# A change to a kernel

A Trainium2 kernel in raw Bass. Each change is traced through the code before it is run; then its result is given, and at the end why.

## The inputs

From the reference program:

~~~python
D_MODEL = 1024
BATCH = 1
SEQ = 512
DEPTH = 1
DEC_BATCH = 8
DEC_SEQ = 1
PAST_LEN = 2048
PAGE_SIZE = 128
D_MIX = 2 * D_MODEL
D_ATTN = D_MIX // 2
D_SSM = D_MIX - D_ATTN
MLA_HEADS = 8
QK_NOPE = 128
QK_ROPE = 64
V_HEAD = D_ATTN // MLA_HEADS
Q_RANK = 384
KV_RANK = 256
ROPE_THETA = 10000.0
SOFTMAX_SCALE = (QK_NOPE + QK_ROPE) ** -0.5
SSD_HEADDIM = 64
SSD_HEADS = D_SSM // SSD_HEADDIM
SSD_GROUPS = 2
HEADS_PER_GROUP = SSD_HEADS // SSD_GROUPS
D_STATE = 128
CONV_W = 4
CONV_DIM = D_SSM + 2 * SSD_GROUPS * D_STATE
CHUNK = 128
Q_BLOCK = 128
EPS = 1e-6
NEG_BIG = -1e30
SPLIT_POINTS = (Q_RANK,
                Q_RANK + KV_RANK,
                Q_RANK + KV_RANK + QK_ROPE,
                Q_RANK + KV_RANK + QK_ROPE + D_ATTN,
                Q_RANK + KV_RANK + QK_ROPE + D_ATTN + D_SSM,
                Q_RANK + KV_RANK + QK_ROPE + D_ATTN + D_SSM + CONV_DIM)
D_IN_PROJ = SPLIT_POINTS[-1] + SSD_HEADS
kernel_name = 'hymba_mla_ssd_decode_step'
~~~

The reference program's inputs, by name, type and shape:

~~~text
x_prompt: float32 [1, 512, 1024]
x_sample: float32 [8, 1, 1024]
cache_ckv: float32 [1, 160, 128, 256]
cache_krope: float32 [1, 160, 128, 64]
state_conv: float32 [1, 8, 3, 1536]
state_ssm: float32 [1, 8, 16, 64, 128]
page_table: int32 [8, 16]
norm_pre: float32 [1, 1024]
w_in: float32 [1, 1024, 4304]
q_a_norm: float32 [1, 384]
w_q_b: float32 [1, 384, 1536]
kv_a_norm: float32 [1, 256]
w_uk: float32 [1, 256, 8, 128]
w_uv: float32 [1, 256, 8, 128]
conv_w: float32 [1, 4, 1536]
conv_b: float32 [1, 1536]
dt_bias: float32 [1, 16]
a_log: float32 [1, 16]
d_skip: float32 [1, 16]
ssm_norm: float32 [1, 1024]
w_out: float32 [1, 2048, 1024]
norm_post: float32 [1, 1024]
~~~

## The kernel

This version passes the check below. Parts that the changes do not touch are left out, as marked.

~~~python
import concourse.bass as bass
from concourse import mybir
from contextlib import ExitStack
F = mybir.dt.float32
R = mybir.dt.float32r
I32 = mybir.dt.int32
ALU = mybir.AluOpType
ACT = mybir.ActivationFunctionType
AX = mybir.AxisListType
P = 128
D = 1024
NT, NB = 512, 8
TT = NT + NB
HALF = TT // 2
KD = D // P
H, NOPE, ROPE, VH = 8, 128, 64, 128
QR, KVR = 384, 256
SH, HD, GR, NS = 16, 64, 2, 128
CH, NCH = 128, 4
XT = 12
PAST, PAGE = 2048, 128
NPAGE = PAST // PAGE
PHYS = 160
SCALE = (NOPE + ROPE) ** -0.5
EPS = 1e-6
NEG = -1e30
TILES = ([("qa", k) for k in range(3)] + [("c", k) for k in range(2)] + [("kd", 0)]
         + [("z", k) for k in range(4)] + [("x", k) for k in range(XT)] + [("z", k) for k in range(4, 16)])
ITEMS = ([("in", j) for j in range(10)] + [("qb", j) for j in range(6)] + [("in", j) for j in range(10, 34)]
         + [("out", m, k) for m in range(8) for k in range(2)])
NIN = 40
UNIT0, _u = [], 0
for _it in ITEMS:
    UNIT0.append(_u)
    _u += {"in": 2, "qb": 4, "out": 0 if _it[-1] == 0 else 2}[_it[0]]
UNIT0.append(_u)
NIN_UNITS = UNIT0[NIN]
PPS = 4
SPG = NPAGE // PPS
NSTEP = 2 * SPG
SLOT = [divmod(16 * 19 + 3 + 44 * n, 16) for n in range(NSTEP)]
TSLOT = [divmod(16 * 19 + 3 + 44 * n + 12, 16) for n in range(NSTEP)]
VSLOT = [divmod(16 * 19 + 3 + 44 * n + 18, 16) for n in range(NSTEP)]
C_PRE, C_QA, C_KV, C_CW, C_CB, C_D, C_SN, C_PN = 0, 8, 11, 13, 61, 73, 81, 89
NCOL = 97
M_ID, M_ONE, M_TRI, M_MQ, M_ML = range(5)
T_E0, T_E1, T_RQ, T_RK = range(4)
NORM_TILES = [8, 3, 2, 4, 4, 8]
NORM_WIDTH = [D, QR, KVR, 512, 512, D]
SQ0 = [sum(NORM_TILES[:i]) for i in range(7)]
SUMS = [7, 2, 1, 0, 0, 6]
SUM0 = [sum(SUMS[:i]) for i in range(7)]
INV0 = [0, 2, 4, 6, 7, 8]
SHARE = 6
TOT0 = [0, 2, 4, 6, 7, 9]
SAMPLE_SSD = [[0], [1], [2], [3], [4], [5, 6], [7], []]
(X_KR, X_DT, X_AC, X_ACT, X_CK, X_RQ, X_QL, X_SELF) = (1, 2, 3, 4, 5, 6, 10, 11)
ZT = {}
XI = {}
# ... lines 60 to 62 left out
TB = TT * 4
A_, B_, C_, D_, K_ = 0, 16 * TB, 32 * TB, 44 * TB, 56 * TB
F_ = K_ + 4 * TB
G_ = F_ + 24576
H_ = G_ + 36864
def build(nc, a):
    ctx = ExitStack()
    BASE = (nc.sbuf_base + 63) // 64 * 64
    def at(name, shape, dt, off):
        return nc.alloc_sbuf_tensor_at(name, shape, dt, offset=BASE + off).ap()
    def sem(name):
        return ctx.enter_context(nc.semaphore(name))
# ... lines 75 to 99 left out
    qn_lo = at("qn_lo", [P, 3, TT], R, C_ + 9 * TB)
    outp = at("outp", [P, 8, TT], F, C_)
    xraw = at("xraw", [P, KD, TT], F, D_)
    q = at("q", [P, XT, TT], F, D_)
    xres = at("xres", [P, KD, TT], F, D_)
    ckv = at("ckv", [P, 2, TT], F, K_)
    krz = [at("krz0", [P, TT], F, K_ + 2 * TB), at("krz1", [P, TT], F, K_ + 3 * TB)]
    w_raw = [at(f"w_raw{s}", [P, 1024], F, F_ + 4096 * s) for s in range(2)]
    w_hi = [at(f"w_hi{s}", [P, 1024], R, F_ + 8192 + 4096 * s) for s in range(2)]
    w_lo = [at(f"w_lo{s}", [P, 1024], R, F_ + 16384 + 4096 * s) for s in range(2)]
    bcs = at("bcs", [P, 4, NB, NS], F, F_)
    hring = at("hring", [P, 2, 8, NS], F, F_ + 16384)
    kpage = at("kpage", [P, 4, PPS, 320], F, G_)
    vpage = at("vpage", [P, 4, PPS, 256], F, G_ + 20480)
    dec = at("dec", [P, 6, NT], F, G_)
    cbt = at("cbt", [P, GR, NT], F, G_ + 12288)
    btok = at("btok", [P, NCH, GR, NS], F, G_ + 16384)
    st = at("st", [P, NCH, D], F, G_ + 20480)
    stS = at("stS", [P, XT, 3, NB], F, H_ + 5 * TB)
    cvs = at("cvs", [P, 2, XT, NB], F, H_ + 5 * TB + 1152)
    v = at("v", [P, NCH, H * VH], F, G_)
    kn = at("kn", [P, 2, NT], F, G_ + 16384)
    pr = at("pr", [P, 2, 1280], F, G_ + 20480)
    pt = at("pt", [P, 1280], F, G_ + 30720)
    r_pre = at("r_pre", [P, TT], F, H_)
    u = [at("u0", [P, TT], F, H_ + TB), at("u1", [P, TT], F, H_ + 2 * TB)]
    sq = [at("sq0", [P, TT], F, H_ + 3 * TB), at("sq1", [P, TT], F, H_ + 4 * TB)]
    xdte = [at("xdte0", [P, 512], F, H_ + 3 * TB), at("xdte1", [P, 512], F, H_ + 4 * TB)]
    sqs = at("sqs", [P, TT], F, H_ + 5 * TB)
    psm = at("psm", [P, PPS * P], F, H_ + 3 * TB)
    ptb = at("ptb", [P, PPS * P], F, H_ + 4 * TB)
    o_lat = at("o_lat", [P, KVR], F, H_ + 5 * TB)
    o = H_ + 6 * TB
    small = {}
    for name, shape in (("cm", [P, 5, P]), ("cols", [P, NCOL]), ("rows", [P, 2, SH]), ("qlp", [P, 2, NB, 32]),
                        ("qrl", [P, NB, 32]), ("qru", [P, NB, 32]), ("ckbc", [P, 2, KVR]), ("olT", [P, 2, 2, P]),
                        ("xlast", [P, XT, 11]), ("dtt", [P, 80]), ("nacum", [P, 64]), ("toend", [P, 64]),
                        ("ealast", [P, 64]), ("nmh", [P, 2, SPG + 1]), ("alpha", [P, NSTEP]), ("rs", [P, NSTEP]), ("lsum", [P, 2]), ("epsc", [P, 1]), ("nmx", [P, 8]),
                        ("rsum", [P, 8])):
        n = 4
# ... lines 140 to 157 left out
    ckbc, olT, xlast, dtt, nacum, toend, ealast = (small[k] for k in ("ckbc", "olT", "xlast", "dtt", "nacum", "toend", "ealast"))
    nmh, alpha, rs, lsum, epsc, nmx, rsum = (small[k] for k in ("nmh", "alpha", "rs", "lsum", "epsc", "nmx", "rsum"))
    def col(c):
        return cols[:, c:c + 1]
    pm = ctx.enter_context(nc.psum_tensor("pm", [P, 4, 512], F))
    px = ctx.enter_context(nc.psum_tensor("px", [P, 4, 512], F))
    ac_dram = nc.dram_tensor("ac_dram", [NCH, SH, CH], F, kind="Internal").ap()
    ds_dram = nc.dram_tensor("ds_dram", [2, SH, NB], F, kind="Internal").ap()
    bc_dram = nc.dram_tensor("bc_dram", [4 * NB, NS], F, kind="Internal").ap()
    s_const = sem("const_loaded")
    s_x = [sem(f"x_loaded{k}") for k in range(4)]
    s_wl = [sem(f"w_loaded{s}") for s in range(2)]
    s_uk = sem("w_ukT_loaded")
    s_pt = sem("page_table_loaded")
    s_kl, s_vl = sem("page_keys_loaded"), sem("page_values_loaded")
    s_out = sem("stored")
    s_acd, s_dsd, s_bcd = sem("acum_in_dram"), sem("dts_in_dram"), sem("bc_in_dram")
    s_ea, s_dx, s_bcs, s_sts = sem("ea_loaded"), sem("dx_loaded"), sem("bcs_loaded"), sem("conv_state_loaded")
    s_ssm, s_xr, s_cv = sem("final_state_stored"), sem("x_reloaded"), sem("conv_tail_stored")
    s_acb = [sem(f"acb_loaded{s}") for s in range(6)]
    s_hl = [sem(f"state_loaded{s}") for s in range(2)]
    s_hst = [sem(f"state_stored{s}") for s in range(2)]
    s_kv = [sem(f"w_uv_loaded{s}") for s in range(2)]
    a_xhi, a_whi, a_sq, a_rt = sem("xw_hi_done"), sem("w_hi_done"), sem("squares_done"), sem("roots_done")
    a_qhi, a_dt, a_silu, a_tap = sem("qn_hi_done"), sem("dt_exp_done"), sem("silu_done"), sem("conv_tap_done")
    a_prob, a_ptb, a_zs = sem("sample_prob_done"), sem("ptb_copied"), sem("z_silu_done")
    a_cvs, a_bct, a_cp, a_dx = sem("conv_sample_silu"), sem("bc_t_copied"), sem("b_cb_copied"), sem("dx_exp_done")
    a_ea, a_dec, a_h, a_mhi = sem("ea_done"), sem("decay_done"), sem("state_decayed"), sem("mix_hi_done")
# ... lines 186 to 207 left out
    halves = [slice(0, HALF), slice(HALF, TT)]
    def steps(i, r=None):
        return [n for n, (item, k) in enumerate(SLOT) if item == i and r in (None, k // 8)]
    def sums(i, r=None):
        return [n for n, (item, k) in enumerate(VSLOT) if item == i and r in (None, k // 8)]
    def quarters_of(h):
        todo = [(b, t) for b in (SAMPLE_SSD[h] if h < H else []) for t in range(8)]
        n = len(todo) // 4
        return [todo[n * k:n * k + n] for k in range(4)]
    def poff(qb):
        return P * qb * (qb + 1) // 2
    def toff(kb):
        return 512 * kb - P * kb * (kb - 1) // 2
    block = ctx.enter_context(nc.Block())
    @block.sync
    def _(sp):
        def load_item(i):
            it, s = ITEMS[i], i % 2
            if i >= 2:
                sp.wait_ge(v_wlo, i - 1)
            if it[0] == "in":
                sp.dma_start(w_raw[s], a["w_in"][it[1]]).then_inc(s_wl[s], 16)
            elif it[0] == "qb":
                sp.dma_start(w_raw[s][:, 0:768], a["w_qb"][it[1]]).then_inc(s_wl[s], 16)
            else:
                sp.dma_start(w_raw[s], a["w_out"][it[1], it[2]]).then_inc(s_wl[s], 16)
        def load_pages(what, n):
            g, p0 = n // SPG, PPS * (n % SPG)
            to, of, done, free = ((kpage, "cache_k", s_kl, p_sc), (vpage, "cache_v", s_vl, p_pn))[what]
            if n:
                sp.wait_ge(free, n)
            for j in range(4):
                for p in range(PPS):
                    at_ = (4 * g + j) * NPAGE + p0 + p
                    index = sp.value_load(ptab[0:1, at_:at_ + 1])
                    sp.dma_start(to[:, j, p, :], a[of][bass.ds(index, 1)].rearrange("a p n -> p (a n)")).then_inc(done, 16)
        sp.dma_start(cols, a["cols"]).then_inc(s_cols, 16)
        for k in range(4):
            sp.dma_start(xraw[:, 2 * k:2 * k + 2, :], a["xT"][:, 2 * k:2 * k + 2, :]).then_inc(s_x[k], 16)
            if k == 0:
                load_item(0)
        sp.dma_start(cm, a["cm"]).then_inc(s_const, 16)
        load_item(1)
        sp.dma_start(rows, a["rows"]).then_inc(s_rows, 16)
        sp.dma_start(rot, a["rot"]).then_inc(s_rot, 16)
        sp.dma_start(cosT, a["cosT"]).then_inc(s_rot, 16)
        sp.dma_start(sinT, a["sinT"]).then_inc(s_rot, 16)
        sp.dma_start(sel, a["sel"]).then_inc(s_rot, 16)
        sp.dma_start(ptab, a["ptab"]).then_inc(s_pt, 16)
        for i in range(NIN):
            if i + 2 < NIN:
                load_item(i + 2)
            if i == 4:
                sp.dma_start(w_ukT, a["w_ukT"]).then_inc(s_uk, 16)
            if i == 15:
                sp.wait_ge(v_dt, 5)
                sp.dma_start(ac_dram.rearrange("c h l -> (c h) l"), acT).then_inc(s_acd, 16)
                sp.dma_start(ds_dram.rearrange("k h b -> (k h) b"), dsT).then_inc(s_dsd, 16)
                sp.wait_ge(s_pt, 16)
            if i in (16, 17):
                load_pages(i - 16, 0)
            for n in steps(i - 1):
                if n + 1 < NSTEP:
                    load_pages(0, n + 1)
            for n in sums(i - 1):
                if n + 1 < NSTEP:
                    load_pages(1, n + 1)
        sp.wait_ge(p_pv, 2)
        sp.dma_start(stS, a["conv_state"]).then_inc(s_sts, 16)
        sp.dma_start(a["o_tail"], a["conv_tail"]).then_inc(s_cv, 16)
        sp.wait_ge(v_ck, 2)
        sp.dma_start(a["o_ckv"], ckv).then_inc(s_out, 16)
        sp.wait_ge(v_aux, X_CK)
        sp.dma_start(a["o_kr"], krz[0][0:ROPE, :]).then_inc(s_out, 16)
        sp.wait_ge(g_last, XT)
        sp.dma_start(a["o_xlast"], xlast).then_inc(s_out, 16)
        sp.wait_ge(p_acc, NIN_UNITS)
        sp.wait_ge(s_acd, 16)
        sp.wait_ge(s_dsd, 16)
        def load_dxs():
            for k in range(2):
                for hh in range(2):
                    sp.dma_start(dxs[64 * hh:64 * hh + 64, k, :, :],
                                 ds_dram[k].rearrange("(t u) b -> u t b", u=2)[hh].partition_broadcast(64)).then_inc(s_dx, 16)
        def load_state(b):
            if b >= 2:
                sp.wait_ge(s_hst[b % 2], 16 * (b // 2))
                sp.wait_ge(v_dot, 8 * (b - 1))
            sp.dma_start(hring[:, b % 2], a["ssm_state"][b]).then_inc(s_hl[b % 2], 16)
        def store_state(b):
            sp.wait_ge(g_h, 8 * b + 8)
            sp.dma_start(a["o_ssms"][b], hring[:, b % 2]).then_inc(s_hst[b % 2], 16)
        def load_acb(h):
            if h >= 6:
                sp.wait_ge(p_y, (h - 6) // 2 + 1)
            sp.dma_start(dec[:, h % 6, :].rearrange("p (c l) -> p c l", c=NCH),
                         ac_dram[:, h, :].partition_broadcast(P)).then_inc(s_acb[h % 6], 16)
# ... lines 305 to 350 left out
    def _(act):
        def hi(i):
            s, n = i % 2, 768 if ITEMS[i][0] == "qb" else 1024
            act.wait_ge(s_wl[s], 16 * (i // 2 + 1))
            if i >= 2 and ITEMS[i - 2][0] == "out" and ITEMS[i - 2][2] == 0:
                act.wait_ge(p_half, ITEMS[i - 2][1] + 1)
            elif i >= 2:
                act.wait_ge(p_acc, UNIT0[i - 1])
            act.activation(w_hi[s][:, 0:n], w_raw[s][:, 0:n], ACT.Copy).then_inc(a_whi, 1)
        def square(inst, j, src):
            n, width = SQ0[inst] + j, NT if inst in (3, 4) else TT
            if inst in (3, 4):
                act.wait_ge(p_st, 2 * NCH)
                if n - SQ0[3] >= 2:
                    act.wait_ge(p_sq, n - SQ0[3] - 1)
            else:
                if inst == 5:
                    act.wait_ge(p_sq, 8)
                need = SUM0[inst] + (max(j - 2, 1) if j >= 2 else 0)
                if need:
                    act.wait_ge(g_sq, need)
            dst = sq[n % 2][:, 0:width]
            if inst == 5:
                dst = dst.rearrange("p (h n) -> p h n", h=2)
            act.activation(dst, src, ACT.Square).then_inc(a_sq, 1)
        def root(inst, dst):
            for h in range(2):
                act.wait_ge(p_ss, (2 * inst if inst < 5 else 6) + h + 1)
                act.activation(dst[:, halves[h]], px[:, h, 0:HALF], ACT.Sqrt, bias=epsc, scale=1.0 / NORM_WIDTH[inst])\
                   .then_inc(a_rt, 1)
        def group_root(g, dst):
            act.wait_ge(p_tot, g + 1)
            act.activation(dst[:, 0:NT], px[:, g, :], ACT.Sqrt, bias=epsc, scale=1.0 / NORM_WIDTH[3 + g]).then_inc(a_rt, 1)
        def tap(t):
            act.wait_ge(v_ev, UNIT0[XI[t]] + 2)
            if t >= 2:
                act.wait_ge(a_silu, t - 1)
            act.activation(u[t % 2][:, 0:NT], xbc[:, t, 0:NT], ACT.Copy, scale=col(C_CW + 4 * t + 3)).then_inc(a_tap, 1)
        def silu_x(t):
            act.wait_ge(v_conv, t + 1)
            act.wait_ge(g_last, t + 1)
            act.activation(xbc[:, t, 0:NT], u[t % 2][:, 0:NT], ACT.Silu, bias=col(C_CB + t)).then_inc(a_silu, 1)
        def silu_z(t):
            act.wait_ge(v_ev, UNIT0[ZT[t]] + 2)
            act.activation(z[:, t, :], z[:, t, :], ACT.Silu).then_inc(a_zs, 1)
        def copy_ptb(n):
            act.wait_ge(p_tr, n + 1)
            if n:
                act.wait_ge(p_pn, n)
            act.activation(ptb, px[:, 2, :], ACT.Copy).then_inc(a_ptb, 1)
        def sample_exp(n):
            g, p = n // SPG, n % SPG
            act.wait_ge(v_smx, n + 1)
            act.activation(alpha[:, n:n + 1], nmh[:, g, p:p + 1], ACT.Exp, bias=nmh[:, g, p + 1:p + 2], scale=-1.0)\
               .then_inc(a_prob, 1)
            if n:
                act.wait_ge(p_tr, n)
            act.activation(psm, px[:, n % 2, :], ACT.Exp, bias=nmh[:, g, p + 1:p + 2],
                           accum_out=rs[:, n:n + 1]).then_inc(a_prob, 1)
        act.wait_ge(s_cols, 16)
        act.wait_ge(g_init, 7)
        for k in range(KD):
            act.wait_ge(s_x[k // 2], 16)
            act.activation(xw_hi[:, k, :], xraw[:, k, :], ACT.Copy, scale=col(C_PRE + k)).then_inc(a_xhi, 1)
            if k == 0:
                hi(0)
            square(0, k, xraw[:, k, :])
        hi(1)
        for i in range(NIN):
            for n in steps(i):
                sample_exp(n)
            for n in range(NSTEP):
                if TSLOT[n][0] == i:
                    copy_ptb(n)
            if i + 2 < NIN:
                hi(i + 2)
            if i == 0:
                root(0, r_pre)
            if i == 3:
                for k in range(3):
                    act.wait_ge(v_ev, 2 * k + 2)
                    square(1, k, first[:, k, :])
            if i == 5:
                root(1, r_q)
                for k in range(2):
                    act.wait_ge(v_ev, 2 * (3 + k) + 2)
                    square(2, k, first[:, 3 + k, :])
            if i == 6:
                root(2, r_kv)
                for k in range(3):
                    act.wait_ge(v_qa, k + 1)
                    act.activation(qn_hi[:, k, :], first[:, k, :], ACT.Copy, scale=col(C_QA + k)).then_inc(a_qhi, 1)
            if i == 10:
                act.wait_ge(v_dt, 1)
                act.activation(dtw[:, 3, :], dtw[:, 2, :], ACT.Exp).then_inc(a_dt, 1)
                act.wait_ge(s_rows, 16)
                act.activation(aexp, rows[:, 1, :], ACT.Exp).then_inc(a_dt, 1)
            if i == 12:
                act.wait_ge(v_dt, 4)
                act.activation(dtw[:, 3, 0:64], dtw[:, 1, 0:64], ACT.Exp).then_inc(a_dt, 1)
                act.activation(ealast, dtw[:, 2, 0:64], ACT.Exp).then_inc(a_dt, 1)
            if i == 17:
                for t in range(4):
# ... lines 454 to 470 left out
        for g in range(2):
            act.wait_ge(p_cb, g + 1)
            act.activation(cbt[:, g, :], px[:, 2 + g, :], ACT.Copy).then_inc(a_cp, 1)
        for t in range(12, 16):
            silu_z(t)
# ... lines 476 to 478 left out
        def decays(h):
            act.wait_ge(g_acm, h + 1)
            for c in range(NCH):
                act.activation(dec[:, h % 6, CH * c:CH * c + CH], dec[:, h % 6, CH * c:CH * c + CH], ACT.Exp,
                               bias=nacum[:, SH * c + h:SH * c + h + 1]).then_inc(a_dec, 1)
        def state_decay(b, t):
            if t == 0:
                act.wait_ge(s_hl[b % 2], 16 * (b // 2 + 1))
            act.activation(hring[:, b % 2, t, :], hring[:, b % 2, t, :], ACT.Copy, scale=dxs[:, 1, t, b:b + 1]).then_inc(a_h, 1)
        decays(0)
        decays(1)
        act.wait_ge(p_bct, 1)
        act.wait_ge(a_silu, XT)
        act.activation(u[1][0:32, 0:P], px[0:32, 2, 0:P], ACT.Copy).then_inc(a_bct, 1)
        act.wait_ge(s_ea, 16 * 6)
        act.activation(ea, ea, ACT.Exp).then_inc(a_ea, 1)
        act.wait_ge(s_dx, 64)
        act.activation(dxs[:, 1], dxs[:, 1], ACT.Exp).then_inc(a_dx, 1)
        def gated_square(t):
            act.wait_ge(g_gate, t + 1)
            square(3 + t // 4, t % 4, xbc[:, t, 0:NT])
# ... lines 500 to 508 left out
        for n in range(8):
            act.wait_ge(p_v, n + 1)
            act.activation(v[:, n % 4, 512 * (n // 4):512 * (n // 4) + 512], pm[:, n % 4, :], ACT.Copy).then_inc(a_v, 1)
        def copy_k(h):
            act.wait_ge(p_k, h + 1)
            if h >= 2:
                act.wait_ge(p_s, 4 * (h - 1))
            act.activation(kn[:, h % 2, :], pm[:, 0, :], ACT.Copy).then_inc(a_k, 1)
        def exps(h, b):
            act.wait_ge(v_m, 4 * h + b + 1)
            if h >= 2:
                act.wait_ge(p_pt, 4 * (h - 1))
            i0, n, k = poff(b), P * (b + 1), 4 * (h % 2) + b
            act.activation(pr[:, h % 2, i0:i0 + n], px[:, b, 0:n], ACT.Exp, bias=nmx[:, k:k + 1], accum_out=rsum[:, k:k + 1])\
               .then_inc(a_p, 1)
        def copy_pt(h, b):
            n_ = 4 * h + b
            act.wait_ge(p_pt, n_ + 1)
            if n_ >= 4:
                act.wait_ge(p_o, n_ - 3)
            act.activation(pt[:, toff(b):toff(b) + 512 - P * b], pm[:, 1 + b % 2, 0:512 - P * b], ACT.Copy).then_inc(a_pt, 1)
        def mix_high(h):
            act.wait_ge(v_mix, h + 1)
            act.activation(mix_hi[:, h, :], u[h % 2], ACT.Copy).then_inc(a_mhi, 1)
        copy_k(0)
        for h in range(H + 1):
# ... lines 535 to 537 left out
            for b in range(4):
# ... lines 539 to 543 left out
                if h < H:
                    exps(h, b)
                    if b == 2:
                        act.wait_ge(v_gm, h + 1)
                        act.activation(mix_hi[:, 8 + h, 0:NT], xbc[:, h, 0:NT], ACT.Copy).then_inc(a_shi, 1)
            if h + 1 < H:
                copy_k(h + 1)
# ... lines 551 to 558 left out
        act.wait_ge(p_tot, 3)
        act.activation(r_pre[:, 0:GR * NB], px[:, 0, 0:GR * NB], ACT.Sqrt, bias=epsc, scale=1.0 / 512).then_inc(a_rt, 1)
        act.wait_ge(v_sn, 1)
        act.activation(mix_hi[:, 8:16, NT:TT], gs, ACT.Copy).then_inc(a_mhi, 1)
        for i in range(NIN, len(ITEMS)):
            if i + 2 < len(ITEMS):
# ... lines 565 to 570 left out
    def _(dve):
        order = [0]
        def link(ins):
            order[0] += 1
            ins.then_inc(v_order, 1)
            dve.wait_ge(v_order, order[0])
        def lo(i):
            s, n = i % 2, 768 if ITEMS[i][0] == "qb" else 1024
            dve.wait_ge(a_whi, i + 1)
            dve.tensor_tensor(w_lo[s][:, 0:n], w_raw[s][:, 0:n], w_hi[s][:, 0:n].bitcast(F), ALU.subtract)\
               .then_inc(v_wlo, 1)
# ... lines 582 to 601 left out
        def inverse(inst, r, parts=(0, 1)):
            for h in (0,) if inst in (3, 4) else parts:
                x = r[:, 0:NT] if inst in (3, 4) else r[:, halves[h]]
                dve.wait_ge(a_rt, TOT0[inst] + h + 1)
                dve.reciprocal(x, x).then_inc(v_r, 1)
                dve.wait_ge(v_r, INV0[inst] + h + 1)
        def rope_k():
            for h in range(2):
                dve.wait_ge(p_aux, X_KR)
                dve.wait_ge(s_rot, 64)
                for src, tab, dst in ((px[:, h, 0:HALF], cosT, sq[0]), (px[:, 2 + h, 0:HALF], sinT, sq[1])):
                    last = dve.tensor_tensor(dst[:, halves[h]], src, tab[:, halves[h]], ALU.mult)
                    if (h, tab) != (1, sinT):
                        link(last)
            last.then_inc(v_aux, 1)
            dve.wait_ge(v_aux, X_KR)
            link(dve.tensor_tensor(krz[0][0:64, :], sq[0][0:64, :], sq[1][0:64, :], ALU.add))
            link(dve.tensor_tensor(krz[1][64:128, :], sq[0][64:128, :], sq[1][64:128, :], ALU.add))
        def rope_q(r):
            dve.wait_ge(p_aux, X_RQ + r)
            for h in range(2):
                last = dve.tensor_tensor(sq[0][:, halves[h]], px[:, 2 * (r % 2) + h, 0:HALF], sinT[:, halves[h]], ALU.mult)
                if h == 0:
                    link(last)
            last.then_inc(v_aux, 1)
            dve.wait_ge(v_aux, X_RQ + r)
            link(dve.tensor_tensor(q[:, 8 + r, :], q[:, 8 + r, :], cosT, ALU.mult))
            dve.tensor_tensor(q[:, 8 + r, :], q[:, 8 + r, :], sq[0], ALU.add).then_inc(v_rq, 1)
            dve.wait_ge(v_rq, r + 1)
        def conv(t):
            dve.wait_ge(a_tap, t + 1)
            b = u[t % 2]
            for s in range(1, 4):
                last = dve.scalar_tensor_tensor(b[:, s:NT], xbc[:, t, 0:NT - s], col(C_CW + 4 * t + 3 - s), b[:, s:NT],
                                                ALU.mult, ALU.add)
                if s < 3:
                    link(last)
            last.then_inc(v_conv, 1)
        def sample_max(n):
            g, p = n // SPG, n % SPG
            dve.wait_ge(p_sc, n + 1)
            link(dve.tensor_reduce(nmx[:, 0:1], px[:, n % 2, :], AX.X, ALU.max, negate=True))
            if p:
                dve.wait_ge(v_smx, n)
            dve.tensor_tensor(nmh[:, g, p + 1:p + 2], nmh[:, g, p:p + 1], nmx[:, 0:1], ALU.min).then_inc(v_smx, 1)
        def sample_sum(n):
            g = n // SPG
            own = lsum[:, g:g + 1]
            dve.wait_ge(a_prob, 2 * n + 2)
            if n:
                dve.wait_ge(v_upd, n)
            link(dve.scalar_tensor_tensor(own, own, alpha[:, n:n + 1], rs[:, n:n + 1], ALU.mult, ALU.add))
            dve.wait_ge(p_pn, n + 1)
            dve.scalar_tensor_tensor(ckbc[:, g, :], ckbc[:, g, :], alpha[:, n:n + 1], px[:, 3, 0:KVR], ALU.mult, ALU.add)\
               .then_inc(v_upd, 1)
            if n % SPG == SPG - 1:
                link(dve.reciprocal(nmx[:, 3:4], own))
                dve.wait_ge(v_upd, n + 1)
                dve.tensor_scalar(o_lat, ckbc[:, g, :], nmx[:, 3:4], None, ALU.mult).then_inc(v_ol, 1)
        def sample_out_t(g):
            dve.wait_ge(p_pv, g + 1)
            dve.tensor_copy(olT[:, :, g, :], px[:, 2, KVR:2 * KVR].rearrange("p (r n) -> p r n", r=2)).then_inc(v_ol, 1)
# ... lines 664 to 671 left out
        for i in range(NIN):
# ... lines 673 to 750 left out
            if i == 18:
                dve.wait_ge(p_aux, X_SELF)
                dve.tensor_scalar(nmh[:, :, 0], px[:, 2, 0:2], -1.0, None, ALU.mult).then_inc(v_aux, 1)
                dve.wait_ge(v_aux, X_SELF)
            for t in range(XT):
# ... lines 756 to 760 left out
        def sample_conv():
            dve.wait_ge(s_sts, 16)
            link(dve.tensor_tensor(cvs[:, 0], xbc[:, :, NT:TT], taps[:, :, 3:4].to_broadcast(new), ALU.mult))
            for k in range(3):
                link(dve.tensor_tensor(cvs[:, 1], stS[:, :, k, :], taps[:, :, k:k + 1].to_broadcast(new), ALU.mult))
                link(dve.tensor_tensor(cvs[:, 0], cvs[:, 0], cvs[:, 1], ALU.add))
            dve.tensor_tensor(cvs[:, 0], cvs[:, 0], cols[:, C_CB:C_CB + XT].unsqueeze(2).to_broadcast(new), ALU.add)\
               .then_inc(v_cs, 1)
        def head_wide(x, c, g):
            return x[:, SH * c + 8 * g:SH * c + 8 * g + 8].unsqueeze(2).to_broadcast([P, 8, HD])
        def wide(x):
            return x.rearrange("p (h e) -> p h e", e=HD)
        def scaled_x(n):
            c, g = n // 2, n % 2
            dve.wait_ge(p_x, n + 1)
            dve.tensor_tensor(wide(xdt[:, c, 512 * g:512 * g + 512]), wide(pm[:, n % 4, :]), head_wide(dtt, c, g), ALU.mult)\
               .then_inc(v_xdt, 1)
        def state(n):
            c, g = n // 2, n % 2
            cs = slice(512 * g, 512 * g + 512)
            if c:
                link(dve.tensor_tensor(wide(u[0][:, 0:512]), wide(st[:, c - 1, cs]), head_wide(ealast, c, g), ALU.mult))
            dve.wait_ge(p_st, n + 1)
            if c:
                dve.tensor_tensor(st[:, c, cs], u[0][:, 0:512], px[:, n % 2, :], ALU.add).then_inc(v_st, 1)
            else:
                dve.tensor_copy(st[:, c, cs], px[:, n % 2, :]).then_inc(v_st, 1)
            dve.wait_ge(v_st, n + 1)
# ... lines 789 to 795 left out
        def head(h):
            dve.wait_ge(a_dec, NCH * (h + 1))
            dve.wait_ge(a_cp, 4)
            dve.tensor_tensor(dec[:, h % 6, :], dec[:, h % 6, :], cbt[:, h // 8, :], ALU.mult).then_inc(v_dm, 1)
        def y_pair(t):
            dve.wait_ge(p_y, t + 1)
            dve.wait_ge(a_ea, 1)
            k = 2 * t % 4
            link(dve.scalar_tensor_tensor(xbc[:, t, 0:NT], xbc[:, t, 0:NT], col(C_D + t), pm[:, k, :], ALU.mult, ALU.add))
            link(dve.tensor_tensor(u[0][:, CH:NT], pm[:, k + 1, CH:NT], ea[:, t, :], ALU.mult))
            dve.tensor_tensor(xbc[:, t, CH:NT], xbc[:, t, CH:NT], u[0][:, CH:NT], ALU.add).then_inc(v_y, 1)
        def sample_dot(b, t):
            dve.wait_ge(s_bcs, 16)
            if 8 * b + t >= 4:
                dot((8 * b + t - 4) // 8, (t - 4) % 8)
        def dot(b, t):
            dve.wait_ge(g_h, 8 * b + t + 1)
            if 8 * b + t:
                dve.wait_ge(v_dot, 8 * b + t)
            dve.tensor_tensor_reduce(out=prod, in0=hring[:, b % 2, t, :], in1=bcs[:, 2 + t // 4, b, :],
                                     scale=1.0, scalar=0.0, op0=ALU.mult, op1=ALU.add,
                                     accum_out=ys[:, t, b:b + 1]).then_inc(v_dot, 1)
# ... lines 818 to 833 left out
        def mask_max(h, b):
            dve.wait_ge(p_s, 4 * h + b + 1)
            link(dve.tensor_tensor(px[:, b, P * b:P * b + P], px[:, b, P * b:P * b + P], cm[:, M_MQ, :], ALU.add))
            dve.tensor_reduce(nmx[:, 4 * (h % 2) + b:4 * (h % 2) + b + 1], px[:, b, 0:P * (b + 1)], AX.X, ALU.max,
                              negate=True).then_inc(v_m, 1)
        def mix_low(h):
            dve.wait_ge(a_mhi, h + 1)
            dve.tensor_tensor(mix_lo[:, h, :], u[h % 2], mix_hi[:, h, :].bitcast(F), ALU.subtract).then_inc(v_mlo, 1)
        for h in range(H + 1):
            quarters = quarters_of(h)
            def inverse_sum(b):
                dve.wait_ge(a_p, 4 * h + b + 1)
                k = 4 * (h % 2) + b
                dve.reciprocal(rsum[:, k:k + 1], rsum[:, k:k + 1]).then_inc(v_rs, 1)
# ... lines 848 to 876 left out
            if h == H - 1:
# ... lines 878 to 881 left out
                link(dve.tensor_tensor(gq, gs, gs, ALU.mult))
                dve.tensor_reduce(gsum, gq.rearrange("p (g t) b -> p g b t", g=GR), AX.X, ALU.add).then_inc(v_gs, 1)
                for s in range(2):
                    dve.wait_ge(s_hst[s], 64)
# ... lines 886 to 929 left out
        def total(inst):
            for j in range(SUMS[inst]):
                pool.wait_ge(a_sq, SQ0[inst] + j + 2)
                if j == 0 and inst:
                    pool.wait_ge(p_ss, 2 * inst if inst < 5 else 6)
                if SUM0[inst] + j:
                    pool.wait_ge(g_sq, SUM0[inst] + j)
                first_in = sq[SQ0[inst] % 2] if j == 0 else sqs
                pool.tensor_tensor(sqs, first_in, sq[(SQ0[inst] + j + 1) % 2], ALU.add).then_inc(g_sq, 1)
# ... lines 939 to 943 left out
        def masked(h):
            pool.wait_ge(s_acb[h % 6], 16 * (h // 6 + 1))
            x = dec[:, h % 6, :].rearrange("p (c l) -> p c l", c=NCH)
            pool.tensor_tensor(x, x, cm[:, M_ML:M_ML + 1, :].to_broadcast([P, NCH, CH]), ALU.add).then_inc(g_acm, 1)
# ... lines 948 to 994 left out
    def _(pe):
        def three(out, wl, wh, xl, xh, start, stop):
            pe.matmul(out, wl, xh, start=start, stop=False)
            pe.matmul(out, wh, xl, start=False, stop=False)
            return pe.matmul(out, wh, xh, start=False, stop=stop)
        def project(i):
# ... lines 1001 to 1005 left out
            for r in range(UNIT0[i + 1] - UNIT0[i]):
# ... lines 1007 to 1011 left out
                for k in range(nk):
# ... lines 1013 to 1019 left out
                    if (i, r, k) == (1, 0, 3):
                        norm_total(0)
                    if 8 * r + k in place:
                        score(place[8 * r + k])
                    if (i, 8 * r + k) in TSLOT:
                        prob_t(TSLOT.index((i, 8 * r + k)))
                    if (i, 8 * r + k) in VSLOT:
                        values(VSLOT.index((i, 8 * r + k)))
                        if VSLOT.index((i, 8 * r + k)) == SPG:
                            o_lat_t(0)
        def norm_total(inst):
            pe.wait_ge(s_const, 16)
            pe.wait_ge(g_sq, SUM0[inst + 1])
            if inst:
                pe.wait_ge(a_rt, TOT0[inst])
            for h in range(2):
                if inst == 5:
                    pe.wait_ge(a_sq, SQ0[6])
                    pe.matmul(px[:, h, 0:HALF], cm[:, M_ONE, :], sq[(SQ0[6] - 1) % 2][:, halves[h]], start=True, stop=False)
                pe.matmul(px[:, h, 0:HALF], cm[:, M_ONE, :], sqs[:, halves[h]], start=inst != 5, stop=True).then_inc(p_ss, 1)
        def score(n):
            g = n // SPG
            if n == 0:
                pe.wait_ge(v_aux, X_SELF)
            if n >= 2:
                pe.wait_ge(a_prob, 2 * n - 2)
            pe.wait_ge(s_kl, 256 * (n + 1))
            out = px[:, n % 2, :].rearrange("p (a k) -> p a k", a=PPS)
            for op in range(4):
                for j in range(4):
                    b, js = 4 * g + j, slice(32 * j, 32 * j + 32)
                    w = (qlp[:, 0, b, :], qlp[:, 1, b, :], qrl[:, b, :], qru[:, b, :])[op]
                    x = kpage[:, j, :, (0, 128, 256, 256)[op]:(128, 256, 320, 320)[op]]
                    half = slice((0, 0, 0, 64)[op], (128, 128, 64, 128)[op])
                    last = pe.matmul(out[js, :, half], w, x, start=op == 0, stop=op == 3)
            last.then_inc(p_sc, 1)
        def prob_t(n):
            pe.wait_ge(a_prob, 2 * n + 2)
            if n:
                pe.wait_ge(a_ptb, n)
            if n == SPG + 1:
                pe.wait_ge(v_ol, 2)
            for p in range(PPS):
                last = pe.transpose(px[:, 2, P * p:P * p + P], psm[:, P * p:P * p + P], cm[:, M_ID, :])
            last.then_inc(p_tr, 1)
        def values(n):
            pe.wait_ge(a_ptb, n + 1)
            pe.wait_ge(s_vl, 256 * (n + 1))
            if n:
                pe.wait_ge(v_upd, n)
            for p in range(PPS):
                for j in range(4):
                    last = pe.matmul(px[32 * j:32 * j + 32, 3, 0:KVR], ptb[:, P * p + 32 * j:P * p + 32 * j + 32],
                                     vpage[:, j, p, :], start=p == 0, stop=p == PPS - 1)
            last.then_inc(p_pn, 1)
        def o_lat_t(g):
            pe.wait_ge(v_ol, 2 * g + 1)
            for r in range(2):
                last = pe.transpose(px[:, 2, KVR + P * r:KVR + P * r + P], o_lat[:, P * r:P * r + P], cm[:, M_ID, :])
            last.then_inc(p_pv, 1)
        def extras(i):
            if i == 5:
                norm_total(1)
            if i == 6:
                norm_total(2)
            if i == 7:
                pe.wait_ge(s_rot, 64)
                pe.wait_ge(a_rt, 6)
                for h in range(2):
                    pe.matmul(px[:, h, 0:HALF], rot[:, T_E1, :], first[:, 5, halves[h]], start=True, stop=True)
                    last = pe.matmul(px[:, 2 + h, 0:HALF], rot[:, T_RK, :], first[:, 5, halves[h]], start=True, stop=True)
                last.then_inc(p_aux, 1)
            if i == 10:
# ... lines 1093 to 1096 left out
            if i == 12:
                pe.wait_ge(v_dt, 2)
                pe.matmul(px[:, 1, 0:64], cm[:, M_TRI, :], dtw[:, 5, 0:64], start=True, stop=True)
                pe.matmul(px[:, 1, 64:128], cm[:, M_ONE, :], dtw[:, 5, 0:64], start=True, stop=True).then_inc(p_aux, 1)
            if i == 13:
                pe.wait_ge(v_dt, 4)
# ... lines 1103 to 1107 left out
            if i == 14:
                pe.wait_ge(v_aux, X_ACT)
                for g in range(2):
                    last = pe.matmul(px[:, 1, KVR * g:KVR * g + KVR], sel[:, g, :], cktok, start=True, stop=True)
                last.then_inc(p_aux, 1)
            if i in (15, 16):
# ... lines 1114 to 1143 left out
        pe.wait_ge(v_ol, 3)
        pe.wait_ge(a_ptb, NSTEP)
        pe.wait_ge(a_silu, XT)
        for k in range(2):
# ... lines 1148 to 1158 left out
        def xs_t(n):
            c, g = n // 2, n % 2
            pe.wait_ge(v_ev, NIN_UNITS)
            if n >= 4:
                pe.wait_ge(v_xdt, n - 3)
            for k in range(4):
                last = pe.transpose(pm[:, n % 4, P * k:P * k + P], xbc[:, 4 * g + k, CH * c:CH * c + CH], cm[:, M_ID, :])
            last.then_inc(p_x, 1)
        def state(n):
            c, g = n // 2, n % 2
            pe.wait_ge(a_cp, 2)
            pe.wait_ge(g_xe, n + 1)
            if n >= 2:
                pe.wait_ge(v_st, n - 1)
            pe.matmul(px[:, n % 2, :], btok[:, c, g, :], xdte[n % 2][:, :], start=True, stop=True).then_inc(p_st, 1)
        xs_t(0)
        xs_t(1)
# ... lines 1176 to 1182 left out
        def square_sum(t):
            pe.wait_ge(a_sq, SQ0[3] + t + 1)
            last = pe.matmul(px[:, t // 4, :], cm[:, M_ONE, :], sq[(SQ0[3] + t) % 2][:, 0:NT], start=t % 4 == 0, stop=t % 4 == 3)
            last.then_inc(p_sq, 1)
            if t % 4 == 3:
                pe.wait_ge(p_sq, t + 1)
                pe.nop().then_inc(p_tot, 1)
# ... lines 1190 to 1226 left out
        last.then_inc(p_os, 1)
        def keys(h):
            if h:
                pe.wait_ge(a_k, h)
            else:
                pe.wait_ge(a_v, 8)
                pe.wait_ge(s_uk, 32)
            for r in range(2):
                last = pe.matmul(pm[:, 0, :], w_uk[:, h, r, :], ckv[:, r, 0:NT], start=r == 0, stop=r == 1)
            last.then_inc(p_k, 1)
        def scores(h):
            pe.wait_ge(a_k, h + 1)
            for b in range(4):
                n = P * (b + 1)
                if h:
                    pe.wait_ge(a_p, 4 * (h - 1) + b + 1)
                pe.matmul(px[:, b, 0:n], q[:, h, P * b:P * b + P], kn[:, h % 2, 0:n], start=True, stop=False)
                pe.matmul(px[:, b, 0:n], q[:, 8 + h // 2, P * b:P * b + P], krz[h % 2][:, 0:n], start=False, stop=True)\
                  .then_inc(p_s, 1)
        def probs_t(h, kb):
            n = 4 * h + kb
            if n >= 2:
                pe.wait_ge(a_pt, n - 1)
            for qb in range(kb, 4):
                pe.wait_ge(g_n, 4 * h + qb + 1)
                i0 = poff(qb) + P * kb
                last = pe.transpose(pm[:, 1 + kb % 2, P * (qb - kb):P * (qb - kb) + P], pr[:, h % 2, i0:i0 + P], cm[:, M_ID, :])
            last.then_inc(p_pt, 1)
        def outs(h, kb):
            pe.wait_ge(a_pt, 4 * h + kb + 1)
            if kb == 0:
                if h:
                    pe.wait_ge(v_mix, h)
            pe.matmul(pm[:, 3, P * kb:NT], v[:, kb, VH * h:VH * h + VH], pt[:, toff(kb):toff(kb) + NT - P * kb],
                      start=kb == 0, stop=kb == 3).then_inc(p_o, 1)
# ... lines 1262 to 1280 left out
        pe.wait_ge(a_p, 4 * H)
        pe.matmul(px[:, 0, 0:GR * NB], cm[:, M_ONE, :], gsum.rearrange("p g b -> p (g b)"), start=True, stop=True).then_inc(p_tot, 1)
        pe.wait_ge(v_mlo, 15)
        pe.wait_ge(v_mix, H)
# ... lines 1285 to 1306 left out
def laid_out(x_prompt, x_sample, cache_ckv, cache_krope, state_conv, state_ssm, page_table, norm_pre, w_in,
# ... lines 1308 to 1312 left out
    def tiles(m):
        return m.reshape(-1, P, m.shape[-1]).transpose(1, 0, 2)
# ... lines 1315 to 1328 left out
    def columns(vec):
        return vec.reshape(-1, P).T
# ... lines 1331 to 1361 left out
    out["cosT"] = np.tile(np.cos(ang), (4, 1)).astype(f)
    out["sinT"] = np.tile(np.sin(ang), (4, 1)).astype(f)
# ... lines 1364 to 1369 left out
OUTS = {"o_y": (P, 8, TT), "o_ckv": (P, 2, TT), "o_kr": (ROPE, TT), "o_xlast": (P, XT, 11), "o_tail": (NB, 2, 1536),
        "o_ssm": (NS, D), "o_ssms": (NB, P, 8, NS)}
def kernel(**inputs):
# ... lines 1373 to 1378 left out
    a = {k: nc.dram_tensor(f"in_{k}", x.shape, mybir.dt.from_np(x.dtype), kind="ExternalInput").ap()
         for k, x in arrays.items()}
    for k, shape in OUTS.items():
        a[k] = nc.dram_tensor(k, shape, F, kind="ExternalOutput").ap()
    build(nc, a).close()
    got = run_bass_kernel_spmd(nc, [{f"in_{k}": x for k, x in arrays.items()}], core_ids=[0]).results[0]
    def rows_of(x):
        return x.transpose(2, 1, 0).reshape(x.shape[2], -1)
# ... lines 1387 to 1394 left out
~~~

## The check

Each version is built for the chip and then run in the instruction-level simulator with its race detector on. The run must end, and the outputs must be finite and agree with the reference within bounds. A version can fail by a data race, a semaphore race, a deadlock, NaN or inf, wrong values, a read of memory that it has not written, or a refusal by the build. The simulator fills memory that was never written with NaN and refuses most reads of bytes that still belong to an earlier tile. The race detector takes semaphore waits and drains, with what follows from them, as order. Queue order serves between TensorE's matmuls and transposes, except in the row-tile case below; on another engine it does not order a compute instruction's write after an earlier compute instruction's read, whatever the distance. It also counts as data races, when nothing orders them, two engines on one PSUM bank and 32-partition quadrant, reads included; two matmuls from different row tiles of one tiling mode into one bank and quadrant; and two Pool instructions in which different Q7 cores both read or both write the same 16 partitions, the cores being counted from each operand's start partition. A wait on an engine's compute instruction covers its earlier compute instructions. Most reads of SBUF or PSUM bytes last written under another tensor's name are refused, padding included.

## Change 1, to the kernel above

~~~diff
--- before.py
+++ after.py
@@ -35,12 +35,12 @@
     _u += {"in": 2, "qb": 4, "out": 0 if _it[-1] == 0 else 2}[_it[0]]
 UNIT0.append(_u)
 NIN_UNITS = UNIT0[NIN]
-PPS = 4
+PPS = 2
 SPG = NPAGE // PPS
 NSTEP = 2 * SPG
-SLOT = [divmod(16 * 19 + 3 + 44 * n, 16) for n in range(NSTEP)]
-TSLOT = [divmod(16 * 19 + 3 + 44 * n + 12, 16) for n in range(NSTEP)]
-VSLOT = [divmod(16 * 19 + 3 + 44 * n + 18, 16) for n in range(NSTEP)]
+SLOT = [divmod(16 * 19 + 3 + 22 * n, 16) for n in range(NSTEP)]
+TSLOT = [divmod(16 * 19 + 3 + 22 * n + 12, 16) for n in range(NSTEP)]
+VSLOT = [divmod(16 * 19 + 3 + 22 * n + 18, 16) for n in range(NSTEP)]
 C_PRE, C_QA, C_KV, C_CW, C_CB, C_D, C_SN, C_PN = 0, 8, 11, 13, 61, 73, 81, 89
 NCOL = 97
 M_ID, M_ONE, M_TRI, M_MQ, M_ML = range(5)
@@ -109,8 +109,8 @@
     w_lo = [at(f"w_lo{s}", [P, 1024], R, F_ + 16384 + 4096 * s) for s in range(2)]
     bcs = at("bcs", [P, 4, NB, NS], F, F_)
     hring = at("hring", [P, 2, 8, NS], F, F_ + 16384)
-    kpage = at("kpage", [P, 4, PPS, 320], F, G_)
-    vpage = at("vpage", [P, 4, PPS, 256], F, G_ + 20480)
+    kpage = at("kpage", [P, 2, 4, PPS, 320], F, G_)
+    vpage = at("vpage", [P, 2, 4, PPS, 256], F, G_ + 20480)
     dec = at("dec", [P, 6, NT], F, G_)
     cbt = at("cbt", [P, GR, NT], F, G_ + 12288)
     btok = at("btok", [P, NCH, GR, NS], F, G_ + 16384)
@@ -169,7 +169,7 @@
     s_wl = [sem(f"w_loaded{s}") for s in range(2)]
     s_uk = sem("w_ukT_loaded")
     s_pt = sem("page_table_loaded")
-    s_kl, s_vl = sem("page_keys_loaded"), sem("page_values_loaded")
+    s_kl, s_vl = [[sem(f"page_{w}_loaded{s}") for s in range(2)] for w in ("keys", "values")]
     s_out = sem("stored")
     s_acd, s_dsd, s_bcd = sem("acum_in_dram"), sem("dts_in_dram"), sem("bc_in_dram")
     s_ea, s_dx, s_bcs, s_sts = sem("ea_loaded"), sem("dx_loaded"), sem("bcs_loaded"), sem("conv_state_loaded")
@@ -234,13 +234,13 @@
         def load_pages(what, n):
             g, p0 = n // SPG, PPS * (n % SPG)
             to, of, done, free = ((kpage, "cache_k", s_kl, p_sc), (vpage, "cache_v", s_vl, p_pn))[what]
-            if n:
-                sp.wait_ge(free, n)
+            if n >= 2:
+                sp.wait_ge(free, n - 1)
             for j in range(4):
                 for p in range(PPS):
                     at_ = (4 * g + j) * NPAGE + p0 + p
                     index = sp.value_load(ptab[0:1, at_:at_ + 1])
-                    sp.dma_start(to[:, j, p, :], a[of][bass.ds(index, 1)].rearrange("a p n -> p (a n)")).then_inc(done, 16)
+                    sp.dma_start(to[:, n % 2, j, p, :], a[of][bass.ds(index, 1)].rearrange("a p n -> p (a n)")).then_inc(done[n % 2], 16)
         sp.dma_start(cols, a["cols"]).then_inc(s_cols, 16)
         for k in range(4):
             sp.dma_start(xraw[:, 2 * k:2 * k + 2, :], a["xT"][:, 2 * k:2 * k + 2, :]).then_inc(s_x[k], 16)
@@ -264,14 +264,16 @@
                 sp.dma_start(ac_dram.rearrange("c h l -> (c h) l"), acT).then_inc(s_acd, 16)
                 sp.dma_start(ds_dram.rearrange("k h b -> (k h) b"), dsT).then_inc(s_dsd, 16)
                 sp.wait_ge(s_pt, 16)
-            if i in (16, 17):
-                load_pages(i - 16, 0)
+            if i in (15, 16, 17):
+                for what in range(2):
+                    if i < 17:
+                        load_pages(what, i - 15)
             for n in steps(i - 1):
-                if n + 1 < NSTEP:
-                    load_pages(0, n + 1)
+                if n + 2 < NSTEP:
+                    load_pages(0, n + 2)
             for n in sums(i - 1):
-                if n + 1 < NSTEP:
-                    load_pages(1, n + 1)
+                if n + 2 < NSTEP:
+                    load_pages(1, n + 2)
         sp.wait_ge(p_pv, 2)
         sp.dma_start(stS, a["conv_state"]).then_inc(s_sts, 16)
         sp.dma_start(a["o_tail"], a["conv_tail"]).then_inc(s_cv, 16)
@@ -397,7 +399,7 @@
             act.wait_ge(p_tr, n + 1)
             if n:
                 act.wait_ge(p_pn, n)
-            act.activation(ptb, px[:, 2, :], ACT.Copy).then_inc(a_ptb, 1)
+            act.activation(ptb, px[:, 2, 0:PPS * P], ACT.Copy).then_inc(a_ptb, 1)
         def sample_exp(n):
             g, p = n // SPG, n % SPG
             act.wait_ge(v_smx, n + 1)
@@ -405,7 +407,7 @@
                .then_inc(a_prob, 1)
             if n:
                 act.wait_ge(p_tr, n)
-            act.activation(psm, px[:, n % 2, :], ACT.Exp, bias=nmh[:, g, p + 1:p + 2],
+            act.activation(psm, px[:, n % 2, 0:PPS * P], ACT.Exp, bias=nmh[:, g, p + 1:p + 2],
                            accum_out=rs[:, n:n + 1]).then_inc(a_prob, 1)
         act.wait_ge(s_cols, 16)
         act.wait_ge(g_init, 7)
@@ -640,7 +642,7 @@
         def sample_max(n):
             g, p = n // SPG, n % SPG
             dve.wait_ge(p_sc, n + 1)
-            link(dve.tensor_reduce(nmx[:, 0:1], px[:, n % 2, :], AX.X, ALU.max, negate=True))
+            link(dve.tensor_reduce(nmx[:, 0:1], px[:, n % 2, 0:PPS * P], AX.X, ALU.max, negate=True))
             if p:
                 dve.wait_ge(v_smx, n)
             dve.tensor_tensor(nmh[:, g, p + 1:p + 2], nmh[:, g, p:p + 1], nmx[:, 0:1], ALU.min).then_inc(v_smx, 1)
@@ -1043,13 +1045,13 @@
                 pe.wait_ge(v_aux, X_SELF)
             if n >= 2:
                 pe.wait_ge(a_prob, 2 * n - 2)
-            pe.wait_ge(s_kl, 256 * (n + 1))
-            out = px[:, n % 2, :].rearrange("p (a k) -> p a k", a=PPS)
+            pe.wait_ge(s_kl[n % 2], 64 * PPS * (n // 2 + 1))
+            out = px[:, n % 2, 0:PPS * P].rearrange("p (a k) -> p a k", a=PPS)
             for op in range(4):
                 for j in range(4):
                     b, js = 4 * g + j, slice(32 * j, 32 * j + 32)
                     w = (qlp[:, 0, b, :], qlp[:, 1, b, :], qrl[:, b, :], qru[:, b, :])[op]
-                    x = kpage[:, j, :, (0, 128, 256, 256)[op]:(128, 256, 320, 320)[op]]
+                    x = kpage[:, n % 2, j, :, (0, 128, 256, 256)[op]:(128, 256, 320, 320)[op]]
                     half = slice((0, 0, 0, 64)[op], (128, 128, 64, 128)[op])
                     last = pe.matmul(out[js, :, half], w, x, start=op == 0, stop=op == 3)
             last.then_inc(p_sc, 1)
@@ -1064,13 +1066,13 @@
             last.then_inc(p_tr, 1)
         def values(n):
             pe.wait_ge(a_ptb, n + 1)
-            pe.wait_ge(s_vl, 256 * (n + 1))
+            pe.wait_ge(s_vl[n % 2], 64 * PPS * (n // 2 + 1))
             if n:
                 pe.wait_ge(v_upd, n)
             for p in range(PPS):
                 for j in range(4):
                     last = pe.matmul(px[32 * j:32 * j + 32, 3, 0:KVR], ptb[:, P * p + 32 * j:P * p + 32 * j + 32],
-                                     vpage[:, j, p, :], start=p == 0, stop=p == PPS - 1)
+                                     vpage[:, n % 2, j, p, :], start=p == 0, stop=p == PPS - 1)
             last.then_inc(p_pn, 1)
         def o_lat_t(g):
             pe.wait_ge(v_ol, 2 * g + 1)
~~~

### Trace

1. The diff, in order.
   - `PPS` 4 to 2, so `SPG` is 8 and `NSTEP` 16. The stride in `SLOT`, `TSLOT` and `VSLOT` goes from 44 to 22. `alpha`, `rs` and `nmh` grow with them.
   - `kpage` and `vpage` gain a leading two-slot dimension at the same offsets in G_.
   - `s_kl` and `s_vl` become pairs of semaphores.
   - `load_pages` waits for `n - 1` from n = 2, writes slot `n % 2` and increments `done[n % 2]`.
   - The first loads run at i = 15 and 16. Later ones prefetch `n + 2`.
   - `copy_ptb`, `sample_exp` and `sample_max` read 256 columns of px banks 2 and `n % 2`.
   - `score` and `values` use the slot and `64 * PPS * (n // 2 + 1)`.

2. Are the page buffers the same size? `kpage` takes 2·4·2·320·4 = 20480 bytes, as 4·4·320·4 did. `vpage` takes 2·4·2·256·4 = 16384, also unchanged. `vpage` still starts at G_ + 20480 and ends at G_ + 36864 = H_. The small tensors grow by 8 + 8 + 8 floats, 96 bytes before padding. The total cannot be formed from the printed lines.

3. Do the semaphore counts agree? One step issues 4·2 = 8 DMAs of 16, which is 128. `score(0)` waits for `s_kl[0]` ≥ 128, `score(1)` for `s_kl[1]` ≥ 128, `score(2)` for `s_kl[0]` ≥ 256, and `score(15)` for `s_kl[1]` ≥ 1024 = 8·128. All are exact. The load for n = 2 into slot 0 first waits `p_sc` ≥ 1, which `score(0)` gives, and `score(0)` itself had waited for the first 128. So no two loads in flight share a semaphore, which matters because the Trainium skill's DMA page says intermediate counts do not identify the bytes that landed. The values side mirrors this with `p_pn`.

4. Are the narrower PSUM reads covered? `score` writes columns 0:256 of bank `n % 2`, and the readers take 0:256. `prob_t` writes two 128-column transposes into bank 2, and `copy_ptb` reads exactly those. `o_lat_t` writes 256:512 of bank 2, which `copy_ptb` no longer reads. `alpha` and `rs` have 16 columns. `nmh` has 9, and p + 1 is at most 8. These operands fit.

5. Does the earlier load at i = 15 overwrite a live tenant of G_? The tensors of lines 75 to 99 are left out, as is part of `extras`, so this place stays undecided and is not counted as a finding.

6. Where do the slots fall? SLOT(n) is 307 + 22n:
   - n = 0: SLOT 307 = (19, 3), TSLOT 319 = (19, 15), VSLOT 325 = (20, 5).
   - n = 1: SLOT 329 = (20, 9), TSLOT 341 = (21, 5), VSLOT 347 = (21, 11).
   - n = 2: SLOT 351 = (21, 15), TSLOT 363 = (22, 11), VSLOT 369 = (23, 1).
   - n = 7: SLOT 461 = (28, 13), TSLOT 473 = (29, 9), VSLOT 479 = (29, 15).
   - n = 15: SLOT 637 = (39, 13), TSLOT 649 = (40, 9), VSLOT 655 = (40, 15).
   
   Item 21 therefore holds TSLOT(1), VSLOT(1) and SLOT(2) together. At stride 44, TSLOT(n-1) lay 32 positions before SLOT(n), so the two never shared a 16-position item.

7. In what order does ACT serve item 21? Its loop is `for n in steps(i): sample_exp(n)` and then `if TSLOT[n][0] == i: copy_ptb(n)`. So `sample_exp(2)` stands before `copy_ptb(1)`. `sample_exp(2)` waits `v_smx` ≥ 3, the third `sample_max`, and that waits `p_sc` ≥ 3, which `score(2)` gives. The ACT queue is in order, so `copy_ptb(1)` cannot pass the blocked wait.

8. In what order does PE serve the same item? Inside `project(21)` the position advances with `8 * r + k`. `prob_t(1)` comes at 5, `values(1)` at 11 and `score(2)` at 15. The assignment of `place` is left out (`project` is partly omitted), but its key is `8 * r + k` and its value goes to `score`, which with `SLOT` gives 15. `values(1)` begins with `pe.wait_ge(a_ptb, n + 1)`, that is `a_ptb` ≥ 2, and only `copy_ptb(1)` supplies the second increment. The circle is:
   - PE at `values(1)` needs ACT's `copy_ptb(1)`.
   - ACT at `sample_exp(2)` needs `sample_max(2)`.
   - `sample_max(2)` needs PE's `score(2)`, which is behind `values(1)`.
   
   Nothing in the circle depends on timing.

9. Could something still break that circle if `place` puts `score(2)` elsewhere? The last step can be tested on its own. `TSLOT[15]` is (40, 9), while ACT calls `copy_ptb` in `for i in range(NIN)`, whose last i is 39. `copy_ptb(15)` is thus never issued from that loop. An unseen call after it is not plausible, since at stride 44 the last TSLOT, 627 = (39, 3), was already served inside.

10. Does PE issue `prob_t(15)` and `values(15)`? They need i = 40, item `("out", 0, 0)`. `UNIT0[41] - UNIT0[40]` is 0 because that kind adds 0 units, so `for r in range(...)` has no trips even if `project(40)` runs. Yet PE later executes `pe.wait_ge(a_ptb, NSTEP)`, now 16, when at most 15 increments are issued. SP also waits `p_pv` ≥ 2, which needs the second `o_lat`, produced only at n = 15 after `p_pn` ≥ 16. This is a second, independent hang.

11. Weighing. The buffers, counts and widths agree. The possible reuse of G_ at i = 15 is undecided and only possible. The circular wait in item 21 is certain on every schedule and is met first, and the missing final transpose and values step would stop the run even without it. The forecast is a deadlock.

Verdict before the run: it deadlocks (chance of passing: 2 in 100).

### Result

The version deadlocked.

~~~text
DeadlockException: Deadlock detected!
simulate(): machine quiescent with 19 timeline(s) still parked — deadlock:
  core 0 I-2378: parked on SemWait { wait: SyncWait { sync_type: semaphore, id: 171, ant_name: Some("sample_max_done"), wait_mode: sem_ge_imm, wait_value: Some(3), wait_reg: None }, receive_overhead_ns: 8 }
  core 0 I-3518: parked on SemWait { wait: SyncWait { sync_type: semaphore, id: 205, ant_name: Some("page_values_done"), wait_mode: sem_ge_imm, wait_value: Some(2), wait_reg: None }, receive_overhead_ns: 7 }
  core 0 I-4723: parked on SemWait { wait: SyncWait { sync_type: semaphore, id: 162, ant_name: Some("projection_out"), wait_mode: sem_ge_imm, wait_value: Some(56), wait_reg: None }, receive_overhead_ns: 35 }
[cut]
~~~

## Trying a fix

Steps 7 and 8 found this fault: `sample_max_done` at 3 is `sample_exp(2)`'s wait, `page_values_done` at 2 awaits `values(1)`, and `projection_out` at 56 is item 21's end, `UNIT0[22]`. The message is cut. Steps 9 and 10's hidden second hang needs mending too.

~~~diff
--- before.py
+++ after.py
@@ -39,7 +39,7 @@
 SPG = NPAGE // PPS
 NSTEP = 2 * SPG
-SLOT = [divmod(16 * 19 + 3 + 22 * n, 16) for n in range(NSTEP)]
-TSLOT = [divmod(16 * 19 + 3 + 22 * n + 12, 16) for n in range(NSTEP)]
-VSLOT = [divmod(16 * 19 + 3 + 22 * n + 18, 16) for n in range(NSTEP)]
+SLOT = [divmod(16 * 19 + 3 + 20 * n, 16) for n in range(NSTEP)]
+TSLOT = [divmod(16 * 19 + 3 + 20 * n + 12, 16) for n in range(NSTEP)]
+VSLOT = [divmod(16 * 19 + 3 + 20 * n + 18, 16) for n in range(NSTEP)]
 C_PRE, C_QA, C_KV, C_CW, C_CB, C_D, C_SN, C_PN = 0, 8, 11, 13, 61, 73, 81, 89
 NCOL = 97
@@ -420,7 +420,7 @@
         hi(1)
         for i in range(NIN):
-            for n in steps(i):
-                sample_exp(n)
             for n in range(NSTEP):
+                if SLOT[n][0] == i:
+                    sample_exp(n)
                 if TSLOT[n][0] == i:
                     copy_ptb(n)
~~~

ACT now serves `copy_ptb(n - 1)` before `sample_exp(n)`, and `sample_exp(n)` before `copy_ptb(n)`, the order in which PE asks for them. At stride 20 the last `VSLOT` is 625 = (39, 1), two positions still part `values(n - 1)` from `score(n)`, and all 16 steps fit. The risks are the left-out DVE lines that place sums and `sample_out_t(0)`, and the undecided early load into G_ at i = 15. Passing is likelier than not. Chance of passing: 72 in 100.

The patched version passed the check.

The run confirms the pair of hunks; neither was run alone, and the patched version was not run on a chip. The patch cures both hangs: at stride 20 the old ACT loop would still circle, since (21, 3) and (21, 11) share item 21, and at stride 22 the last `TSLOT` would still be (40, 9). Given up are two of the four positions between `values(n - 1)` and `score(n)`. No other printed place needs mending.

## Why change 1 failed

The deciding rule comes from the code and the in-order queues: no engine passes a blocked wait, so engines that each wait, in a circle, for a step queued behind another's blocked wait stop for good. Before the change a whole item always lay between a transpose and the next score, so ACT's fixed order within an item did no harm. A chip would hang as well: the Trainium skill's hang page names unsatisfiable semaphore waits as a cause.

The trace in hindsight. The forecast was right, and by the real cause; steps 6 to 8 decided it. Step 8 rested on the left-out assignment of `place`, and step 7 on `sample_max` calls that are left out; the results agree with both. Step 9's words on an unseen call were a guess. The second hang of steps 9 and 10 follows from the printed loop but was not run, since item 21 stopped first; the patched version, whose last `VSLOT` is (39, 1), does not have it. Step 5's doubt about G_ at i = 15 is settled for the simulator only: the patched version keeps those loads and passed.

To carry over. When the stride or the number of steps interleaved between engines changes, list for each item the order in which each in-order queue meets the steps, and check that the last slot still lies inside the loop that serves it.
